# A change to a kernel

A Trainium2 kernel in raw Bass. Each change is traced through the code before it is run; then its result is given, and at the end why.

## The inputs

From the reference program:

~~~python
D_MODEL = 1024
BATCH = 1
SEQ = 256
DEPTH = 1
CHUNK = 64
EPS = 1e-6
D_CONV = D_MODEL
CONV_K = 31
SSM_EXPAND = 2
D_INNER = SSM_EXPAND * D_MODEL
SSM_HEADDIM = 64
SSM_HEADS = D_INNER // SSM_HEADDIM
SSM_GROUPS = 4
SSM_HPG = SSM_HEADS // SSM_GROUPS
SSM_STATE = 128
SSM_CONV_K = 4
N_BRANCHES = 2
IN_GLU = 2 * D_CONV
IN_Z = D_INNER
IN_XBC = D_INNER + 2 * SSM_GROUPS * SSM_STATE
IN_DT = SSM_HEADS
IN_GATE = N_BRANCHES * D_MODEL
D_IN_PROJ = IN_GLU + IN_Z + IN_XBC + IN_DT + IN_GATE
MOE_GROUPS = 8
MOE_EXPERTS_PER_GROUP = 8
N_EXPERTS = MOE_GROUPS * MOE_EXPERTS_PER_GROUP
MOE_TOP_K = 2
D_FF_EXPERT = D_MODEL // 2
MOE_BLOCK = 128
DEPTH_2 = 2
MLA_HEADS = 8
MLA_NOPE = 64
MLA_ROPE = 32
MLA_QK = MLA_NOPE + MLA_ROPE
MLA_V = 64
MLA_Q_RANK = 384
MLA_KV_RANK = 256
ROPE_BASE = 10000.0
Q_BLOCK = 128
GLA_HEADS = 4
GLA_DK = 64
GLA_DV = 128
GLA_GATE_RANK = 16
GLA_TAU = 16.0
GLA_CHUNK = 64
S5_CH = 512
S5_GROUP = 16
S5_GROUPS = S5_CH // S5_GROUP
S5_STATE = 64
def setup_inputs(seed=0):
    out = dict(first_inputs(seed))
    for name, value in second_inputs(seed + 1).items():
        if name != "x":
            out[name + "_2"] = value
    return out
def setup_inputs(seed=0):
    import zlib
    import numpy as np
    out = dict(_drawn_inputs(seed))
    spreads = {}
    factors = {'norm1_g': 7.474,
     'cv_dw_b': 8.0,
     'cv_ln_g': 8.0,
     'cv_ln_b': 8.0,
     'ssm_conv_b': 8.0,
     'd_skip': 99.575,
     'ssm_norm_g': 8.0,
     'b_grp': 8.0,
     'b_er': 7.026,
     'norm1_g_2': 2.864,
     'mla_q_norm_g_2': 8.0,
     'mla_kv_norm_g_2': 8.0,
     'mla_q_head_g_2': 8.0,
     'mla_k_head_g_2': 8.0,
     'gla_b_gate_2': 2.951,
     'gla_out_g_2': 5.898,
     's5_lam_re_2': 64.0,
     's5_lam_im_2': 16.573,
     's5_b_re_2': 31.744,
     's5_b_im_2': 31.768,
     's5_c_re_2': 32.36,
     's5_c_im_2': 32.544,
     's5_log_dt_2': 21.202,
     's5_b_glu_2': 58.622,
     'gate_b_2': 8.0,
     'norm2_g_2': 4.143}
    for name, (base, spread) in spreads.items():
        noise = np.random.default_rng([zlib.crc32(name.encode()), seed]).standard_normal(out[name].shape)
        drawn = base * np.exp(spread * noise) if base else spread * noise
        out[name] = jnp.asarray(drawn.astype(out[name].dtype))
    for name, factor in factors.items():
        out[name] = (out[name] * factor).astype(out[name].dtype)
    return out
~~~

## The kernel

This version passes the check below. Parts that the changes do not touch are left out, as marked.

~~~python
from contextlib import ExitStack
import numpy as np
import concourse.bass as bass
from concourse import mybir
F32 = mybir.dt.float32
I32 = mybir.dt.int32
U32 = mybir.dt.uint32
F32R = mybir.dt.float32r
ALU = mybir.AluOpType
ACT = mybir.ActivationFunctionType
AX = mybir.AxisListType
D = 1024
T = 256
# ... lines 14 to 17 left out
NMORE = NBLK - NEAR
# ... lines 19 to 27 left out
PAR = [("c", 8), ("bada", 48), ("n1g", 8), ("cw", 248), ("cb", 8), ("lng", 8), ("lnb", 8), ("sw", 96), ("sb", 24),
       ("dtb", 1), ("alog", 1), ("dsk", 16), ("sng", 16), ("n2g", 8), ("fg", 8)]
# ... lines 30 to 33 left out
CONST = [("ident", 128), ("ones", 128), ("amask", 128), ("lmask", 128), ("before", 128), ("iota", 256), ("upto", 64),
         ("kthr", 8), ("shift", 1), ("m64", 64), ("first", 2), ("id32", 32), ("cos", 32), ("sin", 32), ("index", 1)]
ROWS = [("brt", 72), ("qhg0", 96), ("khg0", 96), ("qhg1", 96), ("khg1", 96)]
def offsets(table):
    at, out = 0, {}
    for name, width in table:
        out[name] = (at, width)
# ... lines 41 to 46 stand in the diff
    "mm_pt": ("mm_x", 24), "mm_spread": ("mm_rt", 2), "ginv": ("tail", 24), "mm_q": ("x_turned", 8),
    "cut_high": ("fallen", 32), "cut_low": ("pos", 2), "gate_high": ("nt", 4), "gate_low": ("table", 2), "oc_high": ("logits", 1), "oc_low": ("dst", 2),
    "mid_mean": ("neg", 2), "mid_inverse": ("dv", 2), "out_half": ("group_sum", 2), "demodulated": ("asg", 2), "ff_high": ("high", 16), "ff_low": ("low", 16), "mm_ff": ("mm_tail", 24),
    "angle": ("ada_row", 12), "eb": ("exp", 32), "exped": ("ln1p", 1), "gate_ln": ("n1", 8), "nh": ("silu_c", 1), "w_high": ("silu_c", 9), "gelu": ("silu_c", 23), "glu": ("sg", 8),
    "groot": ("uc_high", 8), "gsq": ("xa", 24), "head_root": ("xt", 24), "mg_high": ("yc_high", 8), "n_high": ("z_high", 8), "hid_high": ("zg", 32),
    "at": ("centred", 8), "bc": ("col", 1), "branch": ("conv", 24), "fraction": ("dt", 1), "gate_in": ("gt", 4),
    "gqk": ("mod", 12), "h_mid": ("mu", 1), "h_out": ("n1_scaled", 8), "uc_sum": ("pads", 2), "head_sum": ("pads", 3), "expert_end0": ("par", 16), "expert_end1": ("x", 16), "expert_end2": ("const", 16), "hid_low": ("rest", 1), "hid_sq": ("taps", 8), "hid_sum": ("cs_parts", 1),
# ... lines 54 to 56 left out
class Line:
    def __init__(self, e, sem):
        self.e, self.sem, self.count, self.last = e, sem, {}, None
# ... lines 60 to 66 left out
    def done(self, ins, sem=None):
        sem = self.sem if sem is None else sem
        n = self.count[sem.name] = self.count.get(sem.name, 0) + 1
        ins.then_inc(sem, 1)
        self.last = (sem, n)
        return self.last
class Ring:
    def __init__(self, e, banks, named, emptied):
        self.e, self.banks, self.open, self.named, self.emptied = e, list(banks), set(), named, emptied
    def take(self, name):
        b = next(b for b in self.banks if b not in self.open)
# ... lines 78 to 87 left out
class Kernel:
    def __init__(self, nc, ctx, a, out):
# ... lines 90 to 93 left out
        self.pb = single + [self.pair[:, i, :] for i in range(2)] + [ctx.enter_context(nc.psum_tensor(f"pb{i}", [128, 512], F32)) for i in range(4, 8)]
# ... lines 95 to 98 left out
        self.par_t, self.const_t, self.rows_t = self.sb("par", [128, pn]), self.sb("const", [128, cn]), self.sb("rows", [128, rn])
        self.par = lambda name: self.par_t[:, po[name][0]:po[name][0] + po[name][1]]
# ... lines 101 to 107 left out
            self.ring = first.enter_context(nc.sbuf_tensor("ring", [128, NSLOT, 4096], F32))
            self.ar = first.enter_context(nc.sbuf_tensor("ar", [128, 93, 256], F32))
        self.raw = self.sb("raw", [128, 2, 4096], F32R)
        self.parts = self.sb("parts", [128, 4, 4096], F32R)
# ... lines 112 to 116 left out
        self.held, self.bank = {}, {}
    def sb(self, name, shape, dt=F32):
        return self.ctx.enter_context(self.nc.sbuf_tensor(name, shape, dt))
    def s(self, name):
        name = AFTER[name][0] if name in AFTER else name
        if name not in self.sems:
            self.sems[name] = self.ctx.enter_context(self.nc.semaphore(f"s_{name}"))
        return self.sems[name]
    def at(self, name, n):
        return self.s(name), AFTER[name][1] + n if name in AFTER else n
# ... lines 127 to 132 left out
    def slot(self, i, shape):
# ... lines 134 to 159 left out
        ins = e.matmul(k.pb[SUMS][:, tt:tt + 1], k.tiles(85 + g % 2, 1)[:, 0, 128 * tt:128 * tt + 128], k.con("ones")[:, 0:1],
                       start=(first and tt == 0), stop=(last and tt == 1))
# ... lines 162 to 168 left out
    at = ADDED[name]
# ... lines 170 to 175 left out
    at, sums = ADDED[name], k.tiles(89, 1)[:, 0, :]
# ... lines 177 to 185 left out
def group_square(k, o, m, x):
    if m % 4 == 0 and m >= 8:
        o.e.wait_ge(*k.at("group_summed", m // 4 - 1))
    elif m % 4 and m >= 3:
        before = m - 2 if (m - 2) % 4 else m - 3
        o.e.wait_ge(*k.at("group_added", 3 * (before // 4) + before % 4))
# ... lines 192 to 234 left out
        for _ in range(fills_at(p)):
# ... lines 236 to 252 left out
def mixer_slot(k, e, what, i, shape):
    n = LOADS.index((what, i))
    e.wait_ge(*k.at(f"slot{n % 4}", 16 * (n // 4 + 1)))
    return k.slot(n % 4, shape)
def mixer_sp(k, e):
    a, w_in = k.a, k.a["w_in"]
    e.dma_start(k.par_t[:, :], a["par"]).then_inc(k.s("par"), 16)
    e.dma_start(k.h[:, :, :], a["xT"].rearrange("(k p) n -> p k n", p=128)).then_inc(k.s("x"), 16)
    e.dma_start(k.const_t[:, :], a["const"]).then_inc(k.s("const"), 16)
    for n, (what, i) in enumerate(LOADS):
        if n >= 4:
            e.wait_ge(*mixer_used(k, *LOADS[n - 4]))
        c0 = {"ada": 512 * i, "a": 512 * i, "b": 1024 + 512 * i, "x": 4096 + 512 * i, "dt": 0, "f": 2048 + 512 * i if i < 4 else 5152 + 512 * i}[what]
        wide = 128 if what == "dt" else 512
        w = {"ada": a["w_ada"], "dt": a["w_dt"]}.get(what, w_in)
        e.dma_start(k.slot(n % 4, [128, 8, wide]), w_tile(w, 0, 8, c0, c0 + wide)).then_inc(k.s(f"slot{n % 4}"), 16)
    for n, (what, i) in enumerate(TAIL_LOADS):
        if n < 2:
            e.wait_ge(*mixer_used(k, *last_in_slot(n)))
        else:
            e.wait_ge(*k.at("low", 2 * n - 2))
# ... lines 274 to 276 left out
        e.dma_start(k.slot(n % 2, [128, 16, 256] if what == "ssm" else [128, 8, 512]), src).then_inc(k.s(f"raw{n % 2}"), 16)
    e.wait_ge(*k.at("mm_tail", 8))
    e.dma_start(k.flat(33, 576).rearrange("p (k n) -> p k n", n=72), a["w_rt"].rearrange("(k p) n -> p k n", p=128)).then_inc(k.s("w_rt"), 16)
# ... lines 280 to 306 left out
        e.matmul(p, wh, both, start=first, stop=False)
        return e.matmul(k.pb[b][:, 0:T], wl, xh, start=False, stop=False)
    e.matmul(k.pb[b][:, 0:T], wl, xh, start=False, stop=False)
    return e.matmul(p, wh, both, start=False, stop=True)
def split_parts(k, j):
    i = LOADS.index(SPLIT[j]) % 4
    low, high = (k.raw[:, i, :] if i < 2 else k.parts[:, i - 2, :]), k.parts[:, 2 + j % 2, :]
    return k.slot(i, [128, 8, 512]), low.rearrange("p (k n) -> p k n", k=8), high.rearrange("p (k n) -> p k n", k=8)
def split_high(k, o, j, half):
    raw, low, high = split_parts(k, j)
    n = LOADS.index(SPLIT[j])
    o.e.wait_ge(*k.at(f"slot{n % 4}", 16 * (n // 4 + 1)))
# ... lines 319 to 323 left out
def split_low(k, o, j, half):
    raw, low, high = split_parts(k, j)
# ... lines 326 to 331 left out
def ada_rows(k, e, ring, blk):
    w = mixer_slot(k, e, "ada", blk, [128, 8, 512])
    b = ring.take(("ada", blk))
    for i in range(4):
        for g in range(4):
            kt, c0 = 4 * (g // 2) + i, 256 * (g % 2)
# ... lines 338 to 344 left out
        ins = e.matmul(k.pb[b][:, i:4:2], k.scratch(17, 256)[:, 128 * i:128 * i + 128], k.con("first"), start=True, stop=True)
    ins.then_inc(k.s("ada_columns"), 1)
    ring.until(b, *k.at("mod", blk + 1))
def mixer_pe(k, e, emptied):
    m_ = Mix(k)
    n1, uc, xa, z = m_.n1, m_.uc, m_.xa, m_.z
    ring = Ring(e, [0, 1, 2, 3, 4, 5, 6], k.bank, emptied)
# ... lines 352 to 359 left out
    def product(name, w, c0, cols=128):
        b = ring.take(name)
        return b, k.group(e, k.pb[b][0:cols, 0:T], [(w[:, i, c0:c0 + cols], rhs[i]) for i in range(8)])
    def projection(what, blk, i):
# ... lines 364 to 373 left out
        _, wl, wh = split_parts(k, j)
# ... lines 375 to 399 left out
    b, ins = product(("dt", 0), mixer_slot(k, e, "dt", 0, [128, 8, 128]), 0)
# ... lines 401 to 412 left out
        b, ins = product(("f", n), w, 128 * (n % 4))
        ins.then_inc(k.s("mm_f"), 1)
        ring.until(b, *k.at("zg", n + 1))
    for _ in range(FIRST_FILLS):
# ... lines 417 to 420 left out
        ins = k.turn(e, k.pb[b][:, 32 * i:32 * i + 32], x, 32)
# ... lines 422 to 487 left out
        (wl, wh), (xl, xh) = w, x
# ... lines 489 to 500 left out
    for j in range(8):
        e.wait_ge(*k.at("low", 2 * j + 2))
# ... lines 503 to 508 left out
        for i in range(cols):
# ... lines 510 to 517 left out
            if n == 18:
                logits = ring.take(("logits", 0))
                e.wait_ge(*k.at("w_rt", 16))
# ... lines 521 to 532 left out
def mixer_ac(k, e, o):
    m_ = Mix(k)
    n1, uc, xa, z, g = m_.n1, m_.uc, m_.xa, m_.z, m_.g
    e.wait_ge(*k.at("par", 16))
# ... lines 537 to 586 left out
    o.done(o.after().activation(m_.ex, m_.ex, ACT.Exp, scale=-1.0))
    o.done(o.after().activation(m_.ea, k.par("alog"), ACT.Exp))
    o.done(o.after().activation(m_.ex, m_.ex, ACT.Ln, bias=1.0), k.s("ln1p"))
# ... lines 590 to 604 left out
    def decay(h):
        lbuf, bc = m_.lb[h % 6], k.pb[k.bank["cs", h // 2]][:, 256 * (h % 2):256 * (h % 2) + 256]
        c0, c1, cr = (m_.col[:, x + h:x + h + 1] for x in (64, 96, 128))
# ... lines 608 to 617 left out
    for _ in range(FIRST_FILLS):
# ... lines 619 to 626 left out
        for _ in range(fills_at(p - 1) if p else 0):
# ... lines 628 to 637 left out
    for _ in range(fills_at(PAIRS)):
# ... lines 639 to 675 left out
def tail_high(k, o, j):
    shape = tail_shape(j)
    slot, landed = tail_raw(j)
    raw, (low, high) = k.slot(slot, [128] + shape), halves(k, j, shape)
    o.e.wait_ge(*k.at(f"raw{slot}", landed))
# ... lines 681 to 691 left out
def tail_low(k, o, j):
    shape = tail_shape(j)
    raw, (low, high) = k.slot(tail_raw(j)[0], [128] + shape), halves(k, j, shape)
    s = shape[0] // 2
    for i in range(2):
        o.e.wait_ge(*k.at("high", 2 * j + i + 1))
        o.done(o.e.tensor_tensor(low[:, s * i:s * i + s, :], raw[:, s * i:s * i + s, :], high[:, s * i:s * i + s, :].bitcast(F32), ALU.subtract), k.s("low"))
def mixer_ve(k, e, o):
# ... lines 700 to 707 left out
    def ada_add(blk):
        e.wait_ge(*k.at("ada_columns", blk + 1))
        c0 = 4 * blk
        o.done(o.after().tensor_tensor(k.mod[:, c0:c0 + 4], k.pb[k.bank["mod", blk]][:, 0:4], k.par("bada")[:, c0:c0 + 4], ALU.add), k.s("mod"))
    e.wait_ge(*k.at("par", 16))
# ... lines 713 to 728 left out
        for _ in range(min(n, ready[0] - taps[0])):
# ... lines 730 to 873 left out
    for j in range(8):
# ... lines 875 to 877 left out
        if j == 7:
            e.wait_ge(*k.at("w_rt", 16))
# ... lines 880 to 911 left out
        self.at, self.f = 0, k.flat(8, 1280)
# ... lines 913 to 940 left out
ORDER = [(q, r, j) for q in range(NBLK // 4) for r in range(3) for j in range(4) if (q, j) != (DOUBLE, 1)]
# ... lines 942 to 947 left out
def matrix_home(k, n, kt):
    where, at = HOMES[n % MATRICES]
    home = k.ring[:, at, :] if where == "ring" else k.flat(at, 4096)
# ... lines 951 to 961 left out
def all_quads(k, e, quad, behind=None):
    for q in range(QUADS):
        if q == QUADS - 1:
            e.wait_ge(*k.at("table", 2))
            count = e.value_load(k.tab[0:1, NMORE:NMORE + 1], min_val=0, max_val=NMORE)
# ... lines 967 to 976 left out
def moe_sp(k, e):
    a = k.a
    held = {}
    def used(n):
        q, r, _ = ORDER[n]
# ... lines 982 to 991 left out
    def quad(q):
# ... lines 993 to 1000 left out
        for r, name in enumerate(("w1", "w3", "w2")):
            kt = 8 if r < 2 else 4
            rows = [slice(0, kt // 2), slice(kt // 2, kt)] if in_halves(q, r) else [slice(0, kt)]
            for half, part in enumerate(rows):
                for j in range(4):
# ... lines 1006 to 1016 left out
                    home = matrix_home(k, n, kt)[:, part, :]
                    landed = k.s(matrix_landed(n, half)[0])
                    if q < NEAR // 4:
                        e.dma_start(home, src).then_inc(landed, 16)
                    else:
                        e.dma_start(home, src, cond=filled[j]).then_inc(landed, 16)
    all_quads(k, e, quad)
def moe_pe(k, e, emptied):
    v = Moe(k)
    emptied[SUMS] = k.at("root", ROOT["h"] + 1)
    ring = Ring(e, [0, 1, 2, SUMS], k.bank, emptied)
# ... lines 1028 to 1031 left out
        ins = k.turn(e, k.pb[lg][:, 72 * tt:72 * tt + 72], v.rl[0:72, 128 * tt:128 * tt + 128], 72)
    ins.then_inc(k.s("logits_turned"), 1)
    ring.until(lg, *k.at("lg", 3))
    for tt in range(2):
        for half in range(2):
# ... lines 1037 to 1039 left out
            ins.then_inc(k.s("n2_turned"), 1)
# ... lines 1041 to 1050 left out
    k.group(e, k.pb[more][0:64, 0:1], [(v.asg[:, i, :], ones[:, 0:1]) for i in range(2)]).then_inc(k.s("counted"), 1)
    def count_more(step):
        p = k.pb[more]
        e.wait_ge(*k.at("blocks", step))
        if step == 1:
            e.matmul(p[0:64, 2:5], k.con("upto")[0:64, :], v.nb, start=True, stop=True)
            e.matmul(p[0:64, 5:8], ones[0:64, 0:64], v.nb, start=True, stop=True).then_inc(k.s("counted"), 1)
        elif step == 2:
            e.matmul(p[0:64, 8:9], k.con("upto")[0:64, :], v.pick[:, 0:1], start=True, stop=True)
            e.matmul(p[0:64, 9:10], ones[0:64, 0:64], v.pick[:, 1:2], start=True, stop=True).then_inc(k.s("counted"), 1)
        else:
            e.matmul(p[0:1, 10:10 + NMORE], k.con("index")[0:64, :], v.cmp, start=True, stop=True)
            e.matmul(p[:, PLACES:PLACES + 64], ones[0:64, :], v.dg, start=True, stop=True).then_inc(k.s("counted"), 1)
# ... lines 1064 to 1152 left out
def moe_ac(k, e, o):
# ... lines 1154 to 1160 left out
    for n in range(4):
        e.wait_ge(*k.at("n2_turned", n + 1))
# ... lines 1163 to 1194 left out
def moe_ve(k, e, o):
# ... lines 1196 to 1200 left out
    o.done(e.tensor_tensor(k.misc[:, 20:28], k.par("fg"), k.par("n1g0"), ALU.mult))
    o.done(e.tensor_tensor(squared_gain(k), k.par("fg"), k.par("fg"), ALU.mult))
    e.wait_ge(*k.at("root", ROOT["h"] + 1))
    o.done(e.reciprocal(v.inv, v.root), k.s("inverse"))
    both = range(2)
# ... lines 1206 to 1253 left out
    def count_more(step):
        p = k.pb[k.bank["count", 0]]
        e.wait_ge(*k.at("counted", step + 1))
# ... lines 1257 to 1261 left out
            o.done(e.tensor_scalar(v.nb[:, 2:3], v.nb[:, 0:1], 1.5, None, ALU.is_gt), k.s("blocks"))
# ... lines 1263 to 1268 left out
            o.done(o.after().tensor_tensor(v.pick[:, 1:2], v.pick[:, 0:1], v.nb[:, 0:1], ALU.mult), k.s("blocks"))
        elif step == 2:
# ... lines 1271 to 1282 left out
            o.done(o.after().tensor_scalar(v.dg, k.con("ident")[0:64, 0:64], v.bs, None, ALU.mult), k.s("blocks"))
        else:
# ... lines 1285 to 1287 left out
            for tt in both:
                o.done(o.after().tensor_tensor(v.ppr[:, tt, :, :], v.oh[:, tt, :, :], b, ALU.mult))
                o.done(o.after().tensor_reduce(v.dst[:, tt, :], v.ppr[:, tt, :, :], AX.X, ALU.add))
                o.done(o.after().tensor_tensor(v.base[:, tt, :], v.base[:, tt, :], v.dst[:, tt, :], ALU.subtract))
# ... lines 1292 to 1295 left out
    def quad(q):
# ... lines 1297 to 1301 left out
        row = o.done(o.after().tensor_scalar(v.row, place, 128.0 * q, None, ALU.subtract))
# ... lines 1303 to 1353 left out
    o.done(e.tensor_copy(final_norm(k), inv))
def final_norm(k):
    return k.tiles(92, 1)[:, 0, :]
# ... lines 1357 to 1361 left out
UNITS = [("cq0", (0, 512), 0, 128, "ve"), ("cq1", None, 128, 128, "ve"), ("cq2", None, 256, 128, "ac"), ("ckv0", None, 384, 128, "ac"),
         ("ckv1", (512, 928), 0, 128, "ac"), ("kpe0", None, 128, 32, "ve"), ("kpe1", None, 128, 32, "ve"), ("gq0", None, 160, 128, "ac"),
         ("gq1", None, 288, 128, "ac"),
         ("su0", (2096, 2608), 128, 128, "ac"), ("su1", None, 256, 128, "ac"), ("su2", None, 384, 128, "ac"), ("gr3", None, 0, 128, "ac"),
         ("su3", (2608, 2736), 0, 128, "ac"),
         ("gk0", (928, 1184), 0, 128, "ac"), ("gk1", None, 128, 128, "ac"),
         ("gv0", (1184, 1696), 0, 512, "ve"), ("gv1", None, 0, 512, "ve"),
         ("lr", (1696, 2096), 0, 16, "ve"), ("gr0", None, 16, 128, "ac"), ("gr1", None, 144, 128, "ac"), ("gr2", None, 272, 128, "ac")]
# ... lines 1370 to 1375 stand in the diff
    n = sum(u[4] == on for u in UNITS)
    return f"unit_{on}", l * n + sum(u[4] == on for u in UNITS[:i + 1])
def after_unit(k, e, l, name):
    sem, n = emptied(name, l)
    e.wait_ge(*k.at(sem, n))
class Units:
    def __init__(self, parts, behind=0):
        self.parts, self.behind, self.asked, self.n = parts, behind, 0, 0
    def more(self, count):
        self.asked += count
        while self.n < self.asked - self.behind:
            self.n += next(self.parts)
    def settle(self):
        while self.n < self.asked:
            self.n += next(self.parts)
    def upto(self, name):
        self.asked = max(self.asked, AT[name] + 1)
        while self.n <= AT[name]:
            self.n += next(self.parts)
PHASES = [("squares", 0), ("sums", 0), ("roots", 0), ("latent", 0)]
for _t in range(2):
    PHASES += [(_p, _t) for _p in ("project", "heads", "head_roots", "rope_q", "turn_q", "rope_k", "turn_k", "keep_k")]
# ... lines 1398 to 1419 left out
    at = sum(FIRST_BRANCH[:step])
    return range(at, at + FIRST_BRANCH[step]) if step >= 0 else range(0)
class Layer:
    def __init__(self, k, l):
# ... lines 1424 to 1445 left out
        self.at = k.scratch(17, 512).rearrange("p (b n) -> p b n", b=2)
# ... lines 1447 to 1454 left out
        f = k.par_t[:, 64:352]
        names = ("lr", "st", "a", "b", "kr", "r", "th", "dn", "e", "s1", "sh", "re", "im", "m2", "cr", "ci", "u", "w")
        self.p = {n: f[:, 16 * i:16 * i + 16] for i, n in enumerate(names)}
# ... lines 1458 to 1463 stand in the diff
        self.low = [k.act[:, (56 + m if m < 24 else m - 24), :] for m in range(32)]
        self.both = [both_halves(k, 56 + m if m < 24 else m - 24, 24 + m) for m in range(32)]
        self.relu, self.hsq = k.tiles(80, 2), k.tiles(82, 2)
def unit_place(v, name):
    for x in ("cq", "ckv", "gq", "gk", "gr", "su"):
        if name.startswith(x) and name[len(x):].isdigit():
# ... lines 1470 to 1476 stand in the diff
def cut_high(k, o, l, b):
    name, raw, high, shape = CUTS[b]
    i, count = k.held[l, name]
    o.e.wait_ge(*k.at(f"layer_slot{i}", count))
# ... lines 1481 to 1485 left out
    for half in range(2):
        o.done(o.e.activation(as_parts(k, high, shape)[:, s * half:s * half + s, :], k.slot(raw, [128] + shape)[:, s * half:s * half + s, :], ACT.Copy), k.s("cut_high"))
def cut_low(k, o, l, b):
    name, raw, high, shape = CUTS[b]
    s = shape[0] // 2
    for half in range(2):
# ... lines 1492 to 1497 stand in the diff
def ff_source(a, l, j):
    if j < 2:
        return w_tile(a["w_out_2"][l], 0, 8, 512 * j, 512 * j + 512)
    if j < 10:
        return w_tile(a["w_ff1_2"][l], 0, 8, 512 * (j - 2), 512 * (j - 2) + 512)
    half, kb = divmod(j - 10, 4)
    return w_tile(a["w_ff2_2"][l], 8 * kb, 8 * kb + 8, 512 * half, 512 * half + 512)
class Slots:
    def __init__(self, k, l):
        self.k, self.l, self.count = k, l, [0] * 4
        self.free = [None] * 4
    def load(self, e, name, i, shape, src, used):
        if self.free[i] is not None:
            e.wait_ge(*self.k.at(*self.free[i]))
        self.count[i] += 16
        e.dma_start(self.k.slot(i, shape), src).then_inc(self.k.s(f"layer_slot{i}"), 16)
        self.k.held[self.l, name] = (i, self.count[i])
        self.free[i] = used
def unit_done(l, i):
    return "mm_unit", l * NUNIT + i + 1
def layer_sp(k, e, l, slots):
    a = k.a
    slots.l = l
    if l:
        slots.free = [("ff_low", 2 * NSPLIT * l - 2), ("ff_low", 2 * NSPLIT * l)] + 2 * [("mm_ff", 72 * l)]
    def columns(name, i):
        at = AT[name]
        c0, c1 = UNITS[at][1]
        last = next((n for n in range(at + 1, NUNIT) if UNITS[n][1]), NUNIT) - 1
        slots.load(e, name, i, [128, 8, c1 - c0], w_tile(a["w_in_2"][l], 0, 8, c0, c1), unit_done(l, last))
    def branch(br, i):
        name = BRANCHES[br][0]
        slots.load(e, name, i, [128, 4, 1024], w_tile(a[name][l], 0, 4, 0, 1024), ("mm_branch", 24 * l + 8 * br + 8))
    columns("cq0", 0)
    columns("ckv1", 1)
    columns("su0", 2)
    slots.load(e, "wq", 3, [128, 3, 768], w_tile(a["mla_w_uq_2"][l], 0, 3, 0, 768), ("mm_kv", 4 * l + 4))
    slots.load(e, "wk", 0, [128, 2, 1024], w_tile(a["mla_w_ukv_2"][l], 0, 2, 0, 1024), ("mm_kv", 4 * l + 4))
    columns("su3", 1)
# ... lines 1537 to 1554 stand in the diff
        else:
            e.wait_ge(*k.at("ff_low", 2 * (NSPLIT * l + j - 1)))
        e.dma_start(k.slot(j % 2, [128, 8, 512]), ff_source(a, l, j)).then_inc(k.s(f"ff_raw{j % 2}"), 16)
def layer_pe(k, e, l, emptied_by):
    v = Layer(k, l)
    n = v.n
    ring, s5_ring, mla_ring = (Ring(e, banks, k.bank, emptied_by) for banks in ([0, 1], [2, 3], [5, 6, 7]))
    def landed(name, shape):
        i, count = k.held[l, name]
        e.wait_ge(*k.at(f"layer_slot{i}", count))
        return k.slot(i, shape)
    def unit_parts():
        for i, (name, cols, at, wide, on) in enumerate(UNITS):
            if cols and i < AT["gate16"]:
                w = landed(name, [128, 8, cols[1] - cols[0]])
            b = ring.take(("unit", l, i))
            if i < NLEAD:
# ... lines 1572 to 1575 left out
                sem, count = emptied(name, l)
                ring.until(b, *k.at(sem, count))
# ... lines 1578 to 1586 left out
            elif i >= AT["gate16"]:
                cut = (i - AT["gate16"]) // 4
                wl, wh = (as_parts(k, s, CUTS[cut][3]) for s in CUTS[cut][1:3])
                c = slice(at, at + 128)
                for j in range(8):
                    e.wait_ge(*k.at("cut_low", 6 * l + 2 * cut + j // 4 + 1))
                    e.wait_ge(*k.at("gate_low", 8 * l + j + 1))
# ... lines 1594 to 1599 stand in the diff
            else:
                ins = k.group(e, k.pb[b][0:wide, 0:T], [(w[:, j, at:at + wide], n[:, j, :]) for j in range(8)])
            ins.then_inc(k.s("mm_unit"), 1)
            sem, count = emptied(name, l)
            ring.until(b, *k.at(sem, count))
            yield 1
    units = Units(unit_parts())
    def project(tt, hb, what):
        ts, at = slice(128 * tt, 128 * tt + 128), 4 * l + 2 * tt + hb
        b = mla_ring.take((what, at))
        if what == "q":
            w = landed("wq", [128, 3, 768])
            k.group(e, k.pb[b][:, 0:384], [(v.cq[:, j, ts], w[:, j, 384 * hb:384 * hb + 384]) for j in range(3)]).then_inc(k.s("mm_q"), 1)
            mla_ring.until(b, *k.at("qm", at + 1))
        else:
            w = landed("wk", [128, 2, 1024])
# ... lines 1616 to 1656 left out
    def main(phase, i):
# ... lines 1658 to 1671 left out
        elif phase == "turn_q":
# ... lines 1673 to 1679 left out
        elif phase == "exp" and i == 0:
            w = landed("lr_gate", [16, 256])
# ... lines 1682 to 1765 left out
        both = [s5_ring.take(("s5_in", 16 * l + 2 * u + q)) for q in range(2)]
        both = sorted(both)
# ... lines 1768 to 1798 left out
    def branch(br, m, ring):
        name, x = BRANCHES[br][0], (v.oa, v.ob, v.oc)[br]
        w, at = None if br == 2 else landed(name, [128, 4, 1024]), 24 * l + 8 * br + m
        e.wait_ge(*k.at(("oa", "ob", "oc")[br], (4 * l + 4, 2 * l + 2, l + 1)[br]))
        b = ring.take(("branch", at))
        if br == 2:
            wl, wh = (as_parts(k, s, CUTS[2][3]) for s in CUTS[2][1:3])
            c = slice(128 * m, 128 * m + 128)
            for i in range(4):
                e.wait_ge(*k.at("cut_low", 6 * l + 4 + i // 2 + 1))
                e.wait_ge(*k.at("oc_low", 4 * l + i + 1))
                e.matmul(k.pb[b][:, 0:T], wh[:, i, c], v.oc_high[:, i, :], start=(i == 0), stop=False)
                e.matmul(k.pb[b][:, 0:T], wl[:, i, c], v.oc_high[:, i, :], start=False, stop=False)
                ins = e.matmul(k.pb[b][:, 0:T], wh[:, i, c], v.oc_low[:, i, :], start=False, stop=(i == 3))
            ins.then_inc(k.s("mm_branch"), 1)
            ring.until(b, *k.at("branch", at + 1))
            return
        k.group(e, k.pb[b][:, 0:T], [(w[:, i, 128 * m:128 * m + 128], x[:, i, :]) for i in range(4)]).then_inc(k.s("mm_branch"), 1)
        ring.until(b, *k.at("branch", at + 1))
# ... lines 1818 to 1823 left out
    ring = wide
# ... lines 1825 to 1829 left out
    def halved_product(b, j, i, x, first, last, late=None, late_from=0):
        wl, wh = halves(k, j, [8, 512])
        c0 = 128 * i
# ... lines 1833 to 1840 left out
    for j in range(10):
        e.wait_ge(*k.at("ff_low", 2 * (NSPLIT * l + j + 1)))
        for i in range(4):
# ... lines 1844 to 1848 left out
            else:
                wl, wh = halves(k, j, [8, 512])
# ... lines 1851 to 1859 left out
    for half in range(2):
        bs = [wide.take(("ff2", 8 * l + 4 * half + i)) for i in range(4)]
        for kb in range(4):
            j = 10 + 4 * half + kb
            e.wait_ge(*k.at("ff_low", 2 * (NSPLIT * l + j + 1)))
            e.wait_ge(*k.at("hid_low", 32 * l + 8 * kb + 8))
            wl, wh = halves(k, j, [8, 512])
# ... lines 1867 to 1884 left out
def ff_raw(k, e, l, j):
    if j == 0:
        i, count = k.held[l, "raw"]
        e.wait_ge(*k.at(f"layer_slot{i}", count))
        return k.slot(i, [128, 8, 512])
    e.wait_ge(*k.at(f"ff_raw{j % 2}", 16 * (9 * l + (j + 1) // 2 if j % 2 else 8 * l + j // 2)))
    return k.slot(j % 2, [128, 8, 512])
def ff_high(k, o, l, j):
    raw, (low, high) = ff_raw(k, o.e, l, j), halves(k, j, [8, 512])
    if j >= 2:
        o.e.wait_ge(*k.at("mm_ff", 72 * l + FF_GROUPS[j - 2]))
    elif j == 1:
        o.e.wait_ge(*k.at("ff_low", 2 * (NSPLIT * l + 1)))
# ... lines 1898 to 1900 left out
    for i in range(2):
        o.done(o.e.activation(high[:, 4 * i:4 * i + 4, :], raw[:, 4 * i:4 * i + 4, :], ACT.Copy), k.s("ff_high"))
def ff_low(k, o, l, j):
    raw, (low, high) = ff_raw(k, o.e, l, j), halves(k, j, [8, 512])
    for i in range(2):
        o.e.wait_ge(*k.at("ff_high", 2 * (NSPLIT * l + j) + i + 1))
        o.done(o.e.tensor_tensor(low[:, 4 * i:4 * i + 4, :], raw[:, 4 * i:4 * i + 4, :], high[:, 4 * i:4 * i + 4, :].bitcast(F32), ALU.subtract), k.s("ff_low"))
def space_steps_ac(k, e, o, l, part):
    p = Layer(k, l).p
    if part == 0:
        o.done(o.after().activation(p["st"], k.par(f"ldt{l}"), ACT.Exp), k.s("s5_step"))
# ... lines 1912 to 1916 left out
def space_steps_ve(k, e, o, l, part):
    p, li = Layer(k, l).p, k.par(f"lim{l}")
# ... lines 1919 to 1924 left out
    if part == 0:
        ts_(p["lr"], k.par(f"lre{l}"), -1e-4, None, ALU.min, ALU.bypass)
# ... lines 1927 to 1930 left out
        ts_(p["kr"], p["kr"], ROUND, None, ALU.subtract, ALU.bypass)
# ... lines 1932 to 1952 left out
    elif part == 4:
# ... lines 1954 to 1959 left out
        tt_(p["ci"], p["u"], p["w"], ALU.subtract)
        tt_(p["ci"], p["ci"], p["m2"], ALU.mult)
def layer_ac(k, e, o, l):
# ... lines 1963 to 1966 left out
    def unit_parts():
        for i, (name, cols, at, wide, on) in enumerate(UNITS):
            if on == "ac":
                e.wait_ge(*k.at("mm_unit", NUNIT * l + i + 1))
                acc = k.pb[k.bank["unit", l, i]][:, 0:T]
                if name.startswith("gate"):
                    m = int(name[4:])
                    if m >= 16:
                        e.wait_ge(*k.at("branch", 24 * l + 8))
                    o.done(e.activation(v.gate[:, m % 16, :], acc, ACT.Sigmoid, bias=k.par(f"gateb{l}")[:, m:m + 1]), k.s("unit_ac"))
# ... lines 1977 to 1982 stand in the diff
        if phase == "squares":
            o.after()
            after_unit(k, e, l, "cq1")
            for n in range(5):
                o.done(e.activation(v.lsq[:, n, :], v.cq[:, n, :] if n < 3 else v.ckv[:, n - 3, :], ACT.Square), k.s("square"))
        elif phase == "roots":
# ... lines 1989 to 1996 left out
        elif phase in ("rope_k", "keep_k"):
            n = 0 if phase == "rope_k" else 1
            for hb in range(2):
# ... lines 2000 to 2002 left out
                o.done(e.activation((v.qt, v.kt)[n][0:96, 4 * hb:4 * hb + 4, 128 * i:128 * i + 128], p, ACT.Copy), k.s("qkt"))
# ... lines 2004 to 2041 left out
        o.done(o.after(t).activation(s, s, ACT.Sin, scale=6.283185))
        o.done(e.activation(c, c, ACT.Sin, scale=-6.283185, bias=k.quarter), k.s("waves"))
# ... lines 2044 to 2046 left out
    def space(step, u):
# ... lines 2048 to 2057 left out
        elif step == "last" and u == 2:
            units.upto("gate15")
            e.wait_ge(*k.at("scanned", 8 * l + 8))
            for m in range(4):
                e.wait_ge(*k.at("mm_glu", 4 * l + m + 1))
                o.done(e.activation(v.sg[:, m, :], k.pb[k.bank["glu", 4 * l + m]][:, 0:T], ACT.Sigmoid, bias=k.par(f"s5bg{l}")[:, m:m + 1]), k.s("glu"))
# ... lines 2064 to 2068 left out
    for m in range(8):
        if m == 7:
            e.wait_ge(*k.at("oc", l + 1))
        o.done(e.activation(v.gate_high[m], v.n[:, m, :], ACT.Copy), k.s("gate_high"))
    cut_high(k, o, l, 1)
    for m in range(4):
        o.done(e.activation(v.oc_high[:, m, :], v.oc[:, m, :], ACT.Copy), k.s("oc_high"))
# ... lines 2076 to 2078 left out
    for m in range(8):
        e.wait_ge(*k.at("mg", 16 * l + 8 + m + 1))
        o.done(e.activation(v.mgh[:, m, :], v.mg[:, m, :], ACT.Copy), k.s("mg_high"))
    for j in range(NSPLIT):
        if j == 0:
            ff_high(k, o, l, 1)
        elif j < NSPLIT - 1:
# ... lines 2086 to 2090 left out
        for i in range(4):
            m = 4 * j + i
            if j < 2:
# ... lines 2094 to 2096 left out
                o.done(e.activation(v.nh[:, m, :], v.n[:, m, :], ACT.Copy), k.s("n_high"))
            elif j < 10:
# ... lines 2099 to 2102 left out
                o.done(e.activation(v.relu[:, m % 2, :], k.pb[k.bank["ff", 72 * l + 8 + m]][:, T:2 * T], ACT.Copy), k.s("relu"))
                for n in ([m - 1] if m else []) + ([31] if m == 31 else []):
                    e.wait_ge(*k.at("hid_sq", 32 * l + n + 1))
                    o.done(e.activation(v.high[n], v.hsq[:, n % 2, :], ACT.Copy), k.s("hid_high"))
            elif j in (13, 17):
# ... lines 2108 to 2111 left out
                o.done(e.activation(v.relu[:, m % 2, :], k.pb[k.bank["ff2", 8 * l + m]][:, T:2 * T], ACT.Copy), k.s("out_half"))
# ... lines 2113 to 2115 left out
                o.done(e.activation(v.gh[:, m, :], k.h[:, m, :], ACT.Identity, scale=k.par("n1g1")[:, m:m + 1]), k.s("gh"))
# ... lines 2117 to 2119 left out
    if l:
        for n in range(4):
            if n % 2 == 0:
                e.wait_ge(*k.at("turned_out", n + 1))
                o.done(o.after().activation(out_tile(k, n), k.pb[k.bank["out", n]][:, :], ACT.Copy), k.s("out_ac"))
def out_tile(k, n):
    return k.flat(4 * (n // 2), 1024)[:, 512 * (n % 2):512 * (n % 2) + 512]
def layer_ve(k, e, o, l):
# ... lines 2128 to 2131 left out
    if l == 0:
        norm = v.norm
        o.done(o.after().tensor_tensor(norm, final_norm(k), inv, ALU.mult))
    o.after()
    def unit_parts():
        for i, (name, cols, at, wide, on) in enumerate(UNITS):
            if on == "ve":
                e.wait_ge(*k.at("mm_unit", NUNIT * l + i + 1))
                to, _ = unit_place(v, name)
# ... lines 2141 to 2147 left out
    units.upto("cq0")
    if l:
        e.wait_ge(*k.at("gh", 16))
# ... lines 2151 to 2159 stand in the diff
        o.done(o.after().reciprocal(iv, rt))
        o.done(o.after().tensor_tensor(x, x, iv.unsqueeze(2).to_broadcast([128, 8, 96]), ALU.mult))
        o.done(o.after().tensor_tensor(x, x, k.row(g).unsqueeze(1).to_broadcast([128, 8, 96]), ALU.mult))
# ... lines 2163 to 2170 left out
        o.done(o.after(t2).tensor_tensor(x1, r[0], r[1], ALU.subtract))
# ... lines 2172 to 2178 left out
    def main(phase, i):
        if phase == "latent":
# ... lines 2181 to 2185 left out
            after_unit(k, e, l, "ckv1")
            o.after()
            for n in range(3):
# ... lines 2189 to 2194 stand in the diff
                if i:
                    e.wait_ge(*k.at("mm_turn", 8 * l + 4))
                e.wait_ge(*k.at("mm_q", at + 1))
                o.done(e.tensor_copy(v.qm[:, hs, :], k.pb[k.bank["q", at]][:, 0:384].rearrange("p (h n) -> p h n", h=4)), k.s("qm"))
                pv = k.pb[k.bank["kv", at]][:, :].rearrange("p (h n) -> p h n", h=4)
# ... lines 2200 to 2205 stand in the diff
                o.done(o.after().tensor_reduce(v.sm[:, 32 * n:32 * n + 8], v.sq, AX.X, ALU.add), k.s("head_sum"))
        elif phase == "rope_q":
            rope(i, 0, v.qm, f"qhg{l}")
# ... lines 2209 to 2230 left out
        elif phase == "prob":
# ... lines 2232 to 2236 left out
            if i == 0:
                e.wait_ge(*k.at("mm_gate", l + 1))
                b = k.pb[k.bank["gate_in", l]]
                for n in range(2):
                    o.done(e.tensor_scalar(v.bc[:, n, :], b[:, 256 * n:256 * n + 256], k.par(f"glab{l}")[:, n:n + 1], None, ALU.add), k.s("gate_in"))
        elif phase == "exp" and i == 3:
            after_unit(k, e, l, "gr2")
# ... lines 2244 to 2249 left out
        elif phase == "keep_p":
# ... lines 2251 to 2256 left out
            if i == 0:
                e.wait_ge(*k.at("gate_ln", l + 1))
                o.done(o.after().scalar_tensor_tensor(v.x, v.bc, 0.0, v.x, ALU.min, ALU.subtract))
# ... lines 2260 to 2302 left out
        elif phase == "ob":
            for n in range(2):
                hs = slice(2 * n, 2 * n + 2)
                e.wait_ge(*k.at("mm_spread", 2 * l + n + 1))
                o.done(e.scalar_tensor_tensor(v.ob[:, hs, :].rearrange("p h n -> p (h n)"), v.gr[:, hs, :].rearrange("p h n -> p (h n)"), k.par(f"gog{l}"),
                                              k.pb[k.bank["spread", 2 * l + n]][:, :], ALU.mult, ALU.mult), k.s("ob"))
    def fraction(u):
        s, c = v.sn[u % 2], v.cs[u % 2]
        e.wait_ge(*k.at("angle", 2 * (8 * l + u + 1)))
        o.done(o.after().tensor_scalar(c, s, ROUND, ROUND, ALU.add, ALU.subtract))
        o.done(o.after().tensor_tensor(s, s, c, ALU.subtract), k.s("fraction"))
    def demodulate(u):
# ... lines 2315 to 2326 left out
        o.done(o.after(t2).tensor_tensor(v.pi, v.pi, v.sy, ALU.subtract))
# ... lines 2328 to 2330 left out
        done = []
# ... lines 2332 to 2341 left out
        o.done(o.after(t2).tensor_tensor(v.sy, v.sy, c, ALU.mult), k.s("scanned"))
    def s5_y(g):
        e.wait_ge(*k.at("mm_out", 8 * l + 2 * g + 2))
# ... lines 2345 to 2351 stand in the diff
            demodulate(u)
        elif step == "scan":
            scan(u)
# ... lines 2355 to 2368 left out
    o.done(o.after(t1).scalar_tensor_tensor(v.ct[1], wide[1], -1.0, wide[2], ALU.mult, ALU.subtract), k.s("s5_c"))
    o.done(o.after(t2).tensor_tensor(v.ct[0], v.ct[0], wide[0], ALU.subtract), k.s("s5_c"))
    def branch(br, m):
        at = 24 * l + 8 * br + m
        acc, g = k.pb[k.bank["branch", at]][:, 0:T], v.gate[:, (8 * br + m) % 16, :]
        e.wait_ge(*k.at("mm_branch", at + 1))
        after_unit(k, e, l, f"gate{8 * br + m}")
        if br == 0:
            o.done(e.tensor_tensor(v.mg[:, m, :], acc, g, ALU.mult), k.s("branch"))
        else:
            t = o.done(e.tensor_tensor(v.tmp[:, m % 2, :], acc, g, ALU.mult), k.s("branch"))
            o.done(o.after(t).tensor_tensor(v.mg[:, m, :], v.mg[:, m, :], v.tmp[:, m % 2, :], ALU.add), k.s("mg"))
    def first_branch(step):
        for m in first_branch_of(step - 1):
            branch(0, m)
    weave(units, main, space, first_branch)
    first_branch(len(TILES))
    def mg_low(m):
        e.wait_ge(*k.at("mg_high", 8 * l + m + 1))
        o.done(e.tensor_tensor(v.mgl[:, m, :], v.mg[:, m, :], v.mgh[:, m, :].bitcast(F32), ALU.subtract), k.s("mg_low"))
    cut_low(k, o, l, 0)
    after_unit(k, e, l, "gate15")
    for m in range(8):
        e.wait_ge(*k.at("gate_high", 8 * l + m + 1))
        o.done(e.tensor_tensor(v.gate_low[:, m, :], v.n[:, m, :], v.gate_high[m].bitcast(F32), ALU.subtract), k.s("gate_low"))
    for m in range(8):
        branch(1, m)
    cut_low(k, o, l, 1)
    for m in range(4):
        e.wait_ge(*k.at("oc_high", 4 * l + m + 1))
        o.done(e.tensor_tensor(v.oc_low[:, m, :], v.oc[:, m, :], v.oc_high[:, m, :].bitcast(F32), ALU.subtract), k.s("oc_low"))
    cut_low(k, o, l, 2)
    units.upto("gate23")
    ff_low(k, o, l, 0)
    for m in range(8):
        branch(2, m)
# ... lines 2405 to 2407 left out
    def hid_low(m):
        e.wait_ge(*k.at("hid_high", 32 * l + m + 1))
        return o.done(e.tensor_tensor(v.low[m], v.hsq[:, m % 2, :], v.high[m].bitcast(F32), ALU.subtract), k.s("hid_low"))
    def n_low(m):
        e.wait_ge(*k.at("n_high", 8 * l + m + 1))
        o.done(e.tensor_tensor(v.nl[:, m, :], v.n[:, m, :], v.nh[:, m, :].bitcast(F32), ALU.subtract), k.s("n_low"))
    low_done = [None, None]
    for j in range(NSPLIT):
        if j == 0:
            ff_low(k, o, l, 1)
        elif j == 2:
            n_low(7)
            add_square(k, o, f"mid{l}", 7)
            ff_low(k, o, l, 3)
        elif j < NSPLIT - 1:
            if j == 4:
                inv = inverse_square(k, o, l)
            ff_low(k, o, l, j + 1)
# ... lines 2426 to 2428 left out
        for i in range(4):
            m = 4 * j + i
            if j < 2:
                e.wait_ge(*k.at("mm_ff", 72 * l + m + 1))
                t = o.done(e.tensor_tensor(k.h[:, m, :], k.pb[k.bank["ff", 72 * l + m]][:, 0:T], k.h[:, m, :], ALU.add), k.s("h_mid"))
                o.done(o.after(t).tensor_scalar(v.n[:, m, :], k.h[:, m, :], k.par(f"n2g{l}")[:, m:m + 1], None, ALU.mult), k.s("n_mid"))
# ... lines 2435 to 2466 left out
def layer_po(k, e, l):
# ... lines 2468 to 2471 left out
    for i, part in enumerate(("re", "im")):
        sb, sc = k.a[f"s5b_{part}{l}"], k.a[f"s5c_{part}{l}"]
        for par in range(2):
            for q in range(4):
                p0 = 32 * q + 16 * par
                e.dma_start(v.bt[i][p0:p0 + 16, :, 64 * par:64 * par + 64], sb.rearrange("(t q) i p -> q i t p", q=8)[2 * q + par]).then_inc(k.s("s5_bc"), 16)
            e.dma_start(v.ct[i][64 * par:64 * par + 64, :, 16 * par:16 * par + 16], sc.rearrange("(s g) p i -> g p s i", g=2)[par]).then_inc(k.s("s5_bc"), 16)
# ... lines 2479 to 2483 left out
def build(nc, a, out):
    with ExitStack() as ctx:
        k = Kernel(nc, ctx, a, out)
        with nc.Block() as block:
            @block.sync
            def _(e):
                mixer_sp(k, e)
                moe_sp(k, e)
                slots = Slots(k, 0)
# ... lines 2493 to 2497 left out
            def _(e):
# ... lines 2499 to 2504 left out
            def _(e):
# ... lines 2506 to 2511 left out
            def _(e):
# ... lines 2513 to 2518 left out
            def _(e):
# ... lines 2520 to 2545 left out
    for name, (at, width) in offsets(PAR)[0].items():
        table[:cols[name].shape[0], at:at + width] = cols[name]
    line = np.zeros((1, sum(w for _, w in ROWS)), np.float32)
    for name, (at, width) in offsets(ROWS)[0].items():
# ... lines 2550 to 2586 left out
~~~

## The check

Each version is built for the chip and then run in the instruction-level simulator with its race detector on. The run must end, and the outputs must be finite and agree with the reference within bounds. A version can fail by a data race, a semaphore race, a deadlock, NaN or inf, wrong values, a read of memory that it has not written, or a refusal by the build. The simulator fills memory that was never written with NaN and refuses most reads of bytes that still belong to an earlier tile.

## Change 1, to the kernel above

~~~diff
--- before.py
+++ after.py
@@ -41,6 +41,7 @@
         at += width
     return out, at
 AFTER = {
+    "front_high": ("counted", 4), "front_low": ("blocks", 3), "unit_high": ("n2_turned", 4), "unit_low": ("w_rt", 16),
     "gss": ("hg", 9), "st": ("logits_turned", 1), "mm_state": ("place", 2),
     "mm_branch": ("ada_columns", 12), "mm_gate": ("ada_rows", 12), "mm_glu": ("cb", 4), "mm_in": ("cs_row", 16), "mm_inner": ("dt_turned", 1),
     "mm_intra": ("mean_sum", 1), "mm_ket": ("mixed", 32), "mm_kv": ("mm_a", 8), "mm_o": ("mm_b", 8), "mm_out": ("mm_dt", 1), "mm_outer": ("mm_f", 32),
@@ -1370,6 +1371,9 @@
 UNITS += [(f"gate{m}", (2736 + 128 * m, 3248 + 128 * m) if m % 4 == 0 else None, 128 * (m % 4), 128, "ac") for m in range(24)]
 AT = {u[0]: i for i, u in enumerate(UNITS)}
 NUNIT = len(UNITS)
+FRONT = ["gq0", "gq1", "su0", "su1", "su2", "gr3", "su3", "gr0", "gr1", "gr2"]
+FRONT_HOME = [0, 1, 2, 0, 1, 2, 0, 1, 0, 1]
+FRONT_BEHIND = {"ckv0": [0, 1, 2], "gq0": [3], "gq1": [4], "su0": [5], "su1": [6], "gv1": [7, 8], "gr0": [9]}
 def emptied(name, l):
     i = AT[name]
     on = UNITS[i][4]
@@ -1458,6 +1462,7 @@
         self.p["mag"], self.p["ph"] = k.misc[:, 32:48], k.misc[:, 48:64]
         self.mg, self.tmp, self.mgl, self.mgh = k.tiles(20, 8), k.tiles(28, 2), k.act[:, 60:68, :], k.act[:, 68:76, :]
         self.nh, self.nl = k.act[:, 8:16, :], k.act[:, 16:24, :]
+        self.fh, self.fl = k.act[:, 41:49, :], k.act[:, 49:57, :]
         self.gate_high = [k.act[:, 79 - m, :] for m in range(8)]
         self.gate_low, self.oc_high, self.oc_low = k.act[:, 0:8, :], k.act[:, 33:37, :], k.act[:, 16:20, :]
         self.high = [k.act[:, 24 + m, :] for m in range(32)]
@@ -1470,7 +1475,7 @@
             to = {"cq": v.cq, "ckv": v.ckv, "gq": v.gq, "gk": v.gk, "gr": v.gr, "su": v.su}[x]
             return to[:, int(name[len(x):]), :], ACT.Silu if x == "gr" else ACT.Copy
     return {"kpe0": v.kpe[:, 0, :], "kpe1": v.kpe[:, 1, :], "gv0": v.gv[:, 0, :], "gv1": v.gv[:, 1, :], "lr": v.lr[0:16, :]}[name], None
-CUTS = [("gate16", 3, 4, [8, 512]), ("gate20", 1, 5, [8, 512]), ("w_br_s5_2", 0, 2, [4, 1024])]
+CUTS = [("gate16", 1, 4, [8, 512]), ("gate20", 3, 5, [8, 512]), ("w_br_s5_2", 0, 2, [4, 1024])]
 def as_parts(k, i, shape):
     x = k.raw[:, i, :] if i < 2 else k.parts[:, i - 2, :]
     return x.rearrange("p (k n) -> p k n", k=shape[0])
@@ -1492,6 +1497,25 @@
         rows = slice(s * half, s * half + s)
         o.e.wait_ge(*k.at("cut_high", 6 * l + 2 * b + half + 1))
         o.done(o.e.tensor_tensor(as_parts(k, raw, shape)[:, rows, :], k.slot(raw, [128] + shape)[:, rows, :], as_parts(k, high, shape)[:, rows, :].bitcast(F32), ALU.subtract), k.s("cut_low"))
+def front_parts(k, l, s):
+    i = AT[FRONT[s]]
+    name, (c0, c1) = next(UNITS[n][0:2] for n in range(i, -1, -1) if UNITS[n][1])
+    at, (slot, count) = UNITS[i][2], k.held[l, name]
+    both = [x.rearrange("p (k n) -> p k n", k=8)[:, :, at:at + 128]
+            for x in (k.ring[:, slot, 0:8 * (c1 - c0)], (k.raw[:, slot, :] if slot < 2 else k.parts[:, slot - 2, :])[:, 0:8 * (c1 - c0)])]
+    home = FRONT_HOME[s]
+    high = k.raw[:, 0, 2048 + 1024 * home:3072 + 1024 * home] if home < 2 else k.parts[:, 1, 2304:3328]
+    return both + [high.rearrange("p (k n) -> p k n", k=8), (f"layer_slot{slot}", count)]
+def front_high(k, o, l, s):
+    raw, _, high, landed = front_parts(k, l, s)
+    o.e.wait_ge(*k.at(*landed))
+    before = [FRONT[t] for t in range(s) if FRONT_HOME[t] == FRONT_HOME[s]]
+    o.e.wait_ge(*k.at(*unit_done(l, AT[before[-1] if before else "ckv0"])))
+    o.done(o.e.activation(high, raw, ACT.Copy), k.s("unit_high"))
+def front_low(k, o, l, s):
+    raw, low, high, _ = front_parts(k, l, s)
+    o.e.wait_ge(*k.at("unit_high", len(FRONT) * l + s + 1))
+    o.done(o.e.tensor_tensor(low, raw, high.bitcast(F32), ALU.subtract), k.s("unit_low"))
 BRANCHES = (("w_br_mla_2", 0), ("w_br_gla_2", 1), ("w_br_s5_2", 2))
 NSPLIT = 18
 FF_GROUPS = [4, 8] + [8 + 4 * (i + 1) for i in range(8)] + [40 + 4 * (i + 1) for i in range(8)]
@@ -1537,18 +1561,18 @@
     columns("gk0", 2)
     columns("gv0", 1)
     columns("lr", 2)
-    columns("gate0", 3)
+    columns("gate0", 1)
     slots.load(e, "lr_gate", 0, [16, 256], a["gla_w_gate_2"][l], ("mm_gate", l + 1))
-    columns("gate4", 1)
+    columns("gate4", 3)
     columns("gate8", 2)
     slots.load(e, "glu", 0, [128, 4, 512], w_tile(a["s5_w_glu_2"][l], 0, 4, 0, 512), ("mm_glu", 4 * l + 4))
-    columns("gate12", 3)
-    branch(0, 1)
+    columns("gate12", 1)
+    branch(0, 3)
     branch(1, 2)
-    columns("gate16", 3)
-    columns("gate20", 1)
+    columns("gate16", 1)
+    columns("gate20", 3)
     branch(2, 0)
-    slots.load(e, "raw", 3, [128, 8, 512], ff_source(a, l, 0), ("ff_low", 2 * (NSPLIT * l + 1)))
+    slots.load(e, "raw", 1, [128, 8, 512], ff_source(a, l, 0), ("ff_low", 2 * (NSPLIT * l + 1)))
     for j in range(1, NSPLIT):
         if j < 3:
             e.wait_ge(*k.at(*slots.free[j % 2]))
@@ -1594,6 +1618,16 @@
                     e.matmul(k.pb[b][:, 0:T], wh[:, j, c], v.gate_high[j], start=(j == 0), stop=False)
                     e.matmul(k.pb[b][:, 0:T], wl[:, j, c], v.gate_high[j], start=False, stop=False)
                     ins = e.matmul(k.pb[b][:, 0:T], wh[:, j, c], v.gate_low[:, j, :], start=False, stop=(j == 7))
+            elif name in FRONT:
+                s = FRONT.index(name)
+                _, wl, wh, _ = front_parts(k, l, s)
+                e.wait_ge(*k.at("unit_low", len(FRONT) * l + s + 1))
+                for j in range(8):
+                    if s == 0:
+                        e.wait_ge(*k.at("front_low", 8 * l + j + 1))
+                    e.matmul(k.pb[b][:, 0:T], wh[:, j, :], v.fh[:, j, :], start=(j == 0), stop=False)
+                    e.matmul(k.pb[b][:, 0:T], wl[:, j, :], v.fh[:, j, :], start=False, stop=False)
+                    ins = e.matmul(k.pb[b][:, 0:T], wh[:, j, :], v.fl[:, j, :], start=False, stop=(j == 7))
             elif name[:-1] in ("kpe", "gv"):
                 ts = slice(128 * int(name[-1]), 128 * int(name[-1]) + 128)
                 ins = k.group(e, k.pb[b][:, 0:wide], [(n[:, j, ts], w[:, j, at:at + wide]) for j in range(8)])
@@ -1977,6 +2011,11 @@
                 else:
                     to, func = unit_place(v, name)
                     o.done(e.activation(to, acc, func), k.s("unit_ac"))
+                if name == "cq2":
+                    for j in range(8):
+                        o.done(e.activation(v.fh[:, j, :], v.n[:, j, :], ACT.Copy), k.s("front_high"))
+                for s in FRONT_BEHIND.get(name, ()):
+                    front_high(k, o, l, s)
             yield 1
     units = Units(unit_parts(), behind=1)
     def main(phase, i):
@@ -2151,9 +2190,10 @@
     for i in range(8):
         o.done(e.tensor_tensor(v.n[:, i, :], v.gh[:, i, :], norm, ALU.mult), k.s("n_in"))
     units.upto("cq1")
-    if l == 0:
-        for m in range(8):
-            o.done(e.scalar_tensor_tensor(k.h[:, m, :], k.h[:, m, :], k.par("fg")[:, m:m + 1], final_norm(k), ALU.mult, ALU.mult), k.s("h_final"))
+    for i in range(8):
+        e.wait_ge(*k.at("front_high", 8 * l + i + 1))
+        o.done(e.tensor_tensor(v.fl[:, i, :], v.n[:, i, :], v.fh[:, i, :].bitcast(F32), ALU.subtract), k.s("front_low"))
+    front_low(k, o, l, 0)
     def rope(tt, i, x, g):
         rt, iv = v.sm[:, 32 * i + 8:32 * i + 16], v.sm[:, 32 * i + 16:32 * i + 24]
         e.wait_ge(*k.at("head_root", 4 * l + 2 * tt + i + 1))
@@ -2189,6 +2229,13 @@
                 o.done(e.scalar_tensor_tensor(v.cq[:, n, :], v.cq[:, n, :], k.par(f"qng{l}")[:, n:n + 1], inv, ALU.mult, ALU.mult), k.s("latent"))
             for n in range(2):
                 o.done(e.scalar_tensor_tensor(v.ckv[:, n, :], v.ckv[:, n, :], k.par(f"kvg{l}")[:, n:n + 1], v.linv, ALU.mult, ALU.mult), k.s("latent"))
+            front_low(k, o, l, 6)
+        elif phase == "roots":
+            front_low(k, o, l, 5)
+        elif (phase, i) == ("turn_q", 0):
+            front_low(k, o, l, 7)
+        elif (phase, i) == ("keep_k", 0):
+            front_low(k, o, l, 8)
         elif phase == "heads":
             for hb in range(2):
                 at, hs = 4 * l + 2 * i + hb, slice(4 * hb, 4 * hb + 4)
@@ -2200,6 +2247,8 @@
                 e.wait_ge(*k.at("mm_kv", at + 1))
                 o.done(e.tensor_copy(v.km[:, hs, 0:64], pv[:, :, 0:64]))
                 o.done(e.tensor_copy(v.v[:, i, hs, :], pv[:, :, 64:128]), k.s("v"))
+            if i:
+                front_low(k, o, l, 9)
             o.done(e.tensor_copy(v.km[:, :, 64:96], v.kpe[:, i, :].unsqueeze(1).to_broadcast([128, 8, 32])))
             for n, x in enumerate((v.qm, v.km)):
                 o.done(o.after().tensor_tensor(v.sq, x, x, ALU.mult))
@@ -2345,7 +2394,14 @@
         o.done(e.scalar_tensor_tensor(v.oc[:, g, :], v.su[:, g, :], k.par(f"s5d{l}")[:, g:g + 1], k.pb[4][:, 0:T], ALU.mult, ALU.add), k.s("s5_y"))
     def space(step, u):
         if step == "make" and u == 0:
+            front_low(k, o, l, 1)
+            front_low(k, o, l, 2)
             fraction(0)
+            if l == 0:
+                for m in range(8):
+                    o.done(e.scalar_tensor_tensor(k.h[:, m, :], k.h[:, m, :], k.par("fg")[:, m:m + 1], final_norm(k), ALU.mult, ALU.mult), k.s("h_final"))
+            front_low(k, o, l, 3)
+            front_low(k, o, l, 4)
         elif step == "demod":
             if u in (2, 4, 6):
                 s5_y(u // 2 - 1)
~~~

### Trace

1. The diff, hunk by hunk.
- AFTER: four names share older semaphores: front_high on counted (+4), front_low on blocks (+3), unit_high on n2_turned (+4), unit_low on w_rt (+16).
- FRONT, FRONT_HOME and FRONT_BEHIND: ten units, three homes for high parts, and the unit behind which each high is made.
- Layer: `fh` is act tiles 41..48, `fl` is 49..56.
- CUTS: gate16 moves from slot 3 to 1, gate20 from 1 to 3.
- front_parts, front_high and front_low are new.
- layer_sp: gate0, gate8k loads, the branches and "raw" swap slots 1 and 3.
- layer_pe: three matmuls per k tile for FRONT units.
- layer_ac: front_high tile copies after cq2, and the FRONT_BEHIND loop.
- layer_ve: front_low tiles replace h_final; front_low(0) follows; front_low(5) to (9) sit in phases; (1) to (4) and the moved h_final sit at space "make", u 0.

2. Do the AFTER offsets fit? moe_pe increments n2_turned once per (tt, half), so 4. w_rt gets one DMA of 16. blocks and counted have left-out lines, but counted shows one increment before count_more and one for each of 3 steps, so 4. `k.at("unit_high", x)` is therefore n2_turned >= 4 + x, which needs x front_high calls. The bases agree where they can be counted.

3. Shapes in front_parts. gq0 and gq1 lie in (512, 928), width 416, slot 1, columns 160..288 and 288..416. su0, su1, su2, gr3 lie in (2096, 2608), width 512, slot 2. su3 is width 128 in slot 1. gr0..gr2 lie in (1696, 2096), width 400, slot 2, at 16, 144, 272, ending at 400. All fit. The highs take 1024 floats: raw slot 0 at 2048 and 3072, and parts 1 at 2304. wk fills 2*1024 = 2048 of slot 0 and wq fills 3*768 = 2304 of slot 3, so the homes start just past them. Whether raw and parts share bytes with ring depends on left-out allocation lines; either way these ranges clear the two loads.

4. Reuse of a home. For s=5 (home 2), `before` is [su0], so front_high waits for su0's unit_done. For s=7 (home 1), before holds gq1 and su2, so the last is su2. For s=9, it is gr0. A high is not overwritten before its PE reader has signalled. The first user of each home waits for ckv0, the last unit of the cq0 columns.

5. Could gate4's load into slot 3 run over home 2? It waits for wq's mm_kv 4l+4. SP first issues gate0's load, which waits for slot 1's previous user, gv0's columns, whose last unit is gv1. SP passes that wait in order, and gv1 follows gr3 in UNITS, so home 2's readers are done. The order holds.

6. Slot 1 for "raw" and then j=1. `slots.free[1]` is now ff_low 2*(NSPLIT*l+1), which is ff_low of j=0. j=1 is loaded into the same slot 1 after that wait, and ff_high(1) has the same wait. ff_low(0) does not depend on j=1, so no cycle is made. The homes chosen by halves() are left out.

7. Who makes each high part? The AC loop reads:
`if on == "ac":` followed at the next indent by `e.wait_ge(...)`, the if/else over gates, then `for s in FRONT_BEHIND.get(name, ()): front_high(k, o, l, s)`. `yield 1` stands one level out. The added loop is at the depth of the wait, so it runs only for units whose `on` is "ac". The keys are ckv0 (ac) -> 0, 1, 2; gq0 (ac) -> 3; gq1 (ac) -> 4; su0 (ac) -> 5; su1 (ac) -> 6; gv1 -> 7, 8; gr0 (ac) -> 9.
UNITS has `("gv1", None, 0, 512, "ve")`. For gv1 the AC generator skips the whole body and only yields.

8. Is there another call of front_high? The printed AC code has only that one, and the other added calls are front_low on VE. The whole of unit_parts in layer_ac is visible between line 1967 and the diff hunk. So in layer 0, s=7 and s=8 are never made.

9. Values by hand for l = 0. After s=0..6, n2_turned is 4 + 7 = 11. VE reaches `(phase, i) == ("turn_q", 0)` and calls front_low(7), whose wait is `k.at("unit_high", 8)`, that is n2_turned >= 12. The only remaining increment is s=9's, made behind gr0. AC makes it after `mm_unit` for gr0. PE makes gr0 after `k.at("unit_low", 8)`, w_rt >= 24. w_rt holds 16 + 7 = 23 until front_low(7) has run. Thus VE waits for AC, AC for PE and PE for VE. No schedule breaks the ring, since n2_turned's other increments ended in the expert phase.

10. The earlier trips. s=0: AC copies after ckv0 take the value to 5, VE front_low(0) passes at 5, w_rt becomes 17, and PE's gq0 waits for exactly 17. A middle trip, s=3: high behind gq0, value 8; VE takes it in space "make". s=5 is called in "roots": its high comes behind su0, which needs unit_low of s=2, called in "make" 0. weave is left out, so whether make comes before roots is not shown; if it did not, this would be a stall too, and of the same kind.

11. Front tiles. AC copies n to fh after cq2, VE waits for `front_high` 8l+i+1 and subtracts, and PE waits for front_low per j on the first unit. VE reaches this after upto("cq1"), and cq2 needs only the plain product, so no cycle arises. The operands are F32R on both matmul sides. What else lives in act 41..56 is partly left out. The moved h_final still reads final_norm at tile 92; whether that tile is reused before then is left out as well.

12. Weighing. The missing highs for gr0 and gr1 are certain on every schedule and stop VE, AC and PE in layer 0 before any output exists. Possible overlaps in left-out buffers rank behind it. The forecast is a deadlock, with VE held at n2_turned >= 12 while the value stays at 11.

Verdict before the run: it deadlocks (chance of passing: 3 in 100).

### Result

The version deadlocked.

~~~text
DeadlockException: Deadlock detected!
simulate(): machine quiescent with 57 timeline(s) still parked — deadlock:
  core 0 I-17586: parked on SemWait { wait: SyncWait { sync_type: semaphore, id: 129, ant_name: Some("s_n2_turned"), wait_mode: sem_ge_imm, wait_value: Some(12), wait_reg: None }, receive_overhead_ns: 7 }
  core 0 I-21121: parked on SemWait { wait: SyncWait { sync_type: semaphore, id: 151, ant_name: Some("s_dt"), wait_mode: sem_ge_imm, wait_value: Some(3), wait_reg: None }, receive_overhead_ns: 8 }
[cut]
~~~

## Trying a fix

Steps 7 to 9 found it: `s_n2_turned` stays at 11 below 12 because the key `gv1` is a "ve" unit. The highs 7 and 8 need an "ac" key between `su1` and `gr0`; `gk1` is the unit whose completion frees slot 2 for their columns. The message is cut.

~~~diff
--- before.py
+++ after.py
@@ -1374,5 +1374,5 @@
 FRONT = ["gq0", "gq1", "su0", "su1", "su2", "gr3", "su3", "gr0", "gr1", "gr2"]
 FRONT_HOME = [0, 1, 2, 0, 1, 2, 0, 1, 0, 1]
-FRONT_BEHIND = {"ckv0": [0, 1, 2], "gq0": [3], "gq1": [4], "su0": [5], "su1": [6], "gv1": [7, 8], "gr0": [9]}
+FRONT_BEHIND = {"ckv0": [0, 1, 2], "gq0": [3], "gq1": [4], "su0": [5], "su1": [6], "gk1": [7, 8], "gr0": [9]}
 def emptied(name, l):
     i = AT[name]
~~~

AC now makes highs 7 and 8 in order, so `s_n2_turned` reaches 13 before `gr0`. Their waits need the `lr` columns, `su2` and `su3`; the load needs only `gk1` and earlier units, so no ring closes there. The home readers remain ordered. The main risk is the left-out `weave`: AC also waited at `s_dt` >= 3 and must reach `gk1` before that. Buffer overlaps or numerical bounds hidden by the deadlock are a smaller risk. Chance of passing: 79 in 100.

The patched version passed the check.

The pass confirms the new key in the simulator, `weave` order included; the patched version was not run on a chip. It cures the fault: highs 7 and 8 now exist, in order. What it gives up is the later place: the scalar engine may wait for the `lr` columns behind `gk1` already. "AC also waited at `s_dt` >= 3" guesses at left-out lines, since no printed AC line makes that wait and the message names no engine. By the printed `AFTER`, `s_dt` >= 3 is `k.at("fraction", 2)`, a count that VE raises in `fraction(1)`, so whichever engine makes that wait waits for VE. No other key needs mending.

## Why change 1 failed

The rule that decides the case comes from the code: a wait for a count needs that many increments to exist ahead of it, whatever the schedule. Before the change `gr0` and `gr1` went through the plain `k.group` branch and read only their columns and `n`, so no engine's unit list had to supply a part for them. A chip would likely hang too (not run); the Trainium skill's "Debugging Trainium Hangs" lists unsatisfiable semaphore waits as a cause.

The trace in hindsight. Step 7 decided it and step 9 gave the parked value.

Step 1 is false in "gate0, gate8k loads, the branches and "raw" swap slots 1 and 3": `gate8`, `branch(1, 2)` and `branch(2, 0)` keep their slots. The loads that move are gate0, gate4, gate12, gate16, gate20, branch 0 and raw.

Step 9's 23 assumes that "make" 0 and "roots" run before "turn_q" 0, which rests on the left-out `weave`. Step 10's doubt about that order is settled for the simulator by the patched version, as is step 11's doubt about tiles 41 to 56 and tile 92. In step 11, the F32R type of the weights is printed with `self.raw` and `self.parts`, but that of `fh` and `fl` rests on the left-out allocation of `k.act`.

To carry over. When a change hangs new work on named units inside a loop that filters by engine, check each key's engine against the filter, then count the increments against the first wait that needs the skipped one.
